# A change to a kernel

A Trainium2 kernel in raw Bass. Each change is traced through the code before it is run; then its result is given, and at the end why.

## The inputs

From the reference program:

~~~python
D_MODEL = 1024
BATCH = 1
SEQ = 512
DEPTH = 1
CTX_LEN = 256
GRID_W = 64
N_SUBLAYERS = 3
D_FF = 2816
FFN_HALF = 0.5
GLA_HEADS = 4
GLA_DK = 64
GLA_DV = 128
GLA_GATE_RANK = 16
GLA_GATE_NORMALIZER = 16.0
HGRN_HEADS = 4
HGRN_DK = 128
HGRN_DV = 128
GLA_QK = GLA_HEADS * GLA_DK
GLA_V = GLA_HEADS * GLA_DV
HGRN_K = HGRN_HEADS * HGRN_DK
HGRN_V = HGRN_HEADS * HGRN_DV
MIX_WIDTH = GLA_V + HGRN_V
IN_SPLITS = (GLA_QK, GLA_QK, GLA_V, GLA_V, GLA_GATE_RANK, GLA_GATE_RANK, HGRN_K, HGRN_K, HGRN_K, HGRN_V, HGRN_V)
IN_WIDTH = sum(IN_SPLITS)
CHUNK = 32
LN_EPS = 1e-5
NORM_EPS = 1e-6
POS_THETA = 10000.0
DN_ALPHA = (2.0 * DEPTH) ** 0.25
DN_BETA = (8.0 * DEPTH) ** -0.25
kernel_name = "hybrid_gla_hgrn2_dit_layer"
_drawn_inputs = setup_inputs
def setup_inputs(seed: int = 0) -> dict:
    key = jax.random.key(seed)
    ks = jax.random.split(key, 24)
    f32 = jnp.float32
    def w(k, shape, fan_in, scale=1.0):
        return jax.random.normal(k, shape, f32) * (scale * fan_in ** -0.5)
    def noise(k, shape, scale):
        return jax.random.normal(k, shape, f32) * scale
    n_mod = 3 * N_SUBLAYERS
    return {
        "x": jax.random.normal(ks[0], (BATCH, SEQ, D_MODEL), f32),
        "c": jax.random.normal(ks[1], (BATCH, D_MODEL), f32),
        "ctx": jax.random.normal(ks[2], (BATCH, CTX_LEN, D_MODEL), f32),
        "c_ctx": jax.random.normal(ks[3], (D_MODEL,), f32),
        "w_ada": w(ks[4], (DEPTH, D_MODEL, n_mod * D_MODEL), D_MODEL, 0.5),
        "b_ada": noise(ks[5], (DEPTH, n_mod * D_MODEL), 0.02),
        "ln_gain": 1.0 + noise(ks[6], (DEPTH, N_SUBLAYERS, D_MODEL), 0.05),
        "ln_bias": noise(ks[7], (DEPTH, N_SUBLAYERS, D_MODEL), 0.02),
        "ffn1_w_in": w(ks[8], (DEPTH, D_MODEL, 2 * D_FF), D_MODEL),
        "ffn1_w_out": w(ks[9], (DEPTH, D_FF, D_MODEL), D_FF, DN_BETA),
        "w_mix_in": w(ks[10], (DEPTH, D_MODEL, IN_WIDTH), D_MODEL),
        "gla_a2_fwd": w(ks[11], (DEPTH, GLA_GATE_RANK, GLA_QK), GLA_GATE_RANK),
        "gla_a2_bwd": w(ks[12], (DEPTH, GLA_GATE_RANK, GLA_QK), GLA_GATE_RANK),
        "gla_a_bias_fwd": noise(ks[13], (DEPTH, GLA_QK), 0.1),
        "gla_a_bias_bwd": noise(ks[14], (DEPTH, GLA_QK), 0.1),
        "hgrn_lb_logits": noise(ks[15], (2, DEPTH + 1, HGRN_K), 0.1),
        "gla_norm_gain": 1.0 + noise(ks[16], (DEPTH, GLA_DV), 0.05),
        "hgrn_norm_gain": 1.0 + noise(ks[17], (DEPTH, HGRN_DV), 0.05),
        "w_mix_out": w(ks[18], (DEPTH, MIX_WIDTH, D_MODEL), MIX_WIDTH, DN_BETA),
        "ffn2_w_in": w(ks[19], (DEPTH, D_MODEL, 2 * D_FF), D_MODEL),
        "ffn2_w_out": w(ks[20], (DEPTH, D_FF, D_MODEL), D_FF, DN_BETA),
    }
def setup_inputs(seed=0):
    import zlib
    import numpy as np
    out = dict(_drawn_inputs(seed))
    spreads = {}
    factors = {'ctx': 7.275,
     'c_ctx': 8.0,
     'b_ada': 5.222,
     'gla_a2_fwd': 3.587,
     'gla_a_bias_fwd': 8.0,
     'gla_a_bias_bwd': 8.0,
     'hgrn_lb_logits': 8.0,
     'gla_norm_gain': 8.0,
     'hgrn_norm_gain': 8.0}
    for name, (base, spread) in spreads.items():
        noise = np.random.default_rng([zlib.crc32(name.encode()), seed]).standard_normal(out[name].shape)
        drawn = base * np.exp(spread * noise) if base else spread * noise
        out[name] = jnp.asarray(drawn.astype(out[name].dtype))
    for name, factor in factors.items():
        out[name] = (out[name] * factor).astype(out[name].dtype)
    return out
~~~

## The kernel

This version passes the check below. Parts that the changes do not touch are left out, as marked.

~~~python
from contextlib import ExitStack
import concourse.bass as bass
from concourse import mybir
F32 = mybir.dt.float32
F32R = mybir.dt.float32r
I32 = mybir.dt.int32
ALU = mybir.AluOpType
ACT = mybir.ActivationFunctionType
P = 128
D = 1024
KT = D // P
FF = 2816
CTX, SEQ = 256, 512
TOK = CTX + SEQ
TT = TOK // 128
TC, TL = CTX // P, SEQ // P
CHUNK = 32
CPT = P // CHUNK
HALF = 64
NH = SEQ // HALF
W = 512
ALPHA = 2.0 ** 0.25
C_GQ, C_GK, C_GV, C_GG, C_LR = 0, 256, 512, 1024, 1536
C_RQ, C_RFF, C_RFB, C_RI, C_RG = 1568, 2080, 2592, 3104, 3616
R_BADA, R_GBIAS, R_LB, R_GAIN, R_C = 0, 72, 76, 92, 94
N_ROWS = 110
SLOT = 8 * 256
ADA_FIRST, ADA_BLOCKS = 8, 36
# ... lines 29 to 56 left out
JOB = {key: i for i, key in enumerate(JOBS)}
# ... lines 58 to 64 left out
def counted(keys):
    return {key: i for i, key in enumerate(keys)}
def out_keys(tag):
    tiles = TC if tag == "C" else TL
    return [(tag, part, half, i) for part in range(len(FFN_PARTS[tag])) for half in range(2) for i in range(tiles)]
Y = counted(out_keys("L1") + out_keys("C") + [("M", p, half, 2 * p + i) for p in range(2) for half in range(2)
                                              for i in range(2)] + out_keys("L2"))
# ... lines 72 to 78 stand in the diff
STAT = counted([("pre", "lat", 0, i) for i in range(TL)] + [("pre", "ctx", 0, i) for i in range(TC)]
               + [("post", "lat", 0, i) for i in range(TL)] + [("pre", "lat", 1, i) for i in range(TL)]
               + [(what, "ctx", 1 if what == "pre" else 0, i) for i in range(TC) for what in ("post", "pre")]
               + [(what, "lat", 2 if what == "pre" else 1, i) for i in range(TL) for what in ("post", "pre")]
# ... lines 83 to 101 left out
def build(nc, t, out):
    with ExitStack() as ctx:
        def sb(name, shape, dt=F32, where=ctx):
            return where.enter_context(nc.sbuf_tensor(name, shape, dt))
        def sem(name):
            return ctx.enter_context(nc.semaphore(name))
        h_hi = sb("h_hi", [P, KT, TOK], F32R)
        h_lo = sb("h_lo", [P, KT, TOK], F32R)
        xl = sb("xl", [P, TL, D])
        ident = sb("ident", [P, P])
        ones = sb("ones", [P, P])
        cols = sb("cols", [P, N_ROWS])
        mods = sb("mods", [P, 72, 2])
        scale1 = sb("scale1", [P, KT, 2])
# ... lines 116 to 118 left out
        c_cols = sb("c_cols", [P, KT, CHUNK])
        quad_sum = sb("quad_sum", [P, 2])
        stats = sb("stats", [P, 12])
        mv = sb("mv", [P, TL + TC, 2])
        std = sb("std", [P, TL + TC])
        rstd = sb("rstd", [P, TL + TC])
        eps_ln = sb("eps_ln", [P, 1])
        eps_rms = sb("eps_rms", [P, 1])
        smask = sb("smask", [P, SEQ], mybir.dt.bfloat16)
# ... lines 128 to 134 left out
        with ExitStack() as s0:
# ... lines 136 to 140 left out
            gate_b = sb("gate_b", [P, D], F32, s0)
            xn = sb("xn", [P, D], F32, s0)
            hfull0 = sb("hfull", [P, KT, P], F32, s0)
            xc = sb("xc", [P, TC, D], F32, s0)
            glu = sb("glu", [P, 2, W], F32, s0)
            ada_block = sb("ada_block", [P, KT, 256], F32, s0)
            ada_row = sb("ada_row", [P, 256], F32, s0)
# ... lines 148 to 163 stand in the diff
                for s in range(2):
                    dst.append(sb(f"half_{kind}{s}", [P, SLOT // 2], dt, s2))
                    beside.append(sb(f"beside_{kind}{s}", [P, SLOT // 2], F32, s2))
            X0, L, K, EX = (b[:, 0:TOK] for b in beside[0:4])
            CS = [b[:, TOK:TOK + CTX] for b in beside[0:2]]
# ... lines 169 to 184 left out
            SQ = sb("squares", [P, SEQ], F32, s2)
        TAIL, TAILU, KINV, QDEC, QST = zip(set0, set1)
        TAILX = [TAIL[d][:, CTX:TOK] for d in range(2)]
# ... lines 188 to 200 stand in the diff
        def tokens_of(tag):
            return (SEQ, CTX) if tag == "C" else (0, SEQ)
        def hidden_of(tag):
            return {"L1": hid_lat, "C": hid_ctx, "L2": hid_last}[tag]
        def h_cols(q):
            what, _, i = list(PRE)[q]
            c0 = (0 if what == "lat" else SEQ) + i * P
            return slice(c0, c0 + P)
# ... lines 209 to 240 left out
        s_quad = sem("quadrant_sum_ready")
        s_const = sem("constants_loaded")
# ... lines 243 to 249 stand in the diff
        s_done = [sem(f"slot{s}_products_done") for s in range(2)]
        s_ada_first = [sem(f"ada_slot{i}_loaded") for i in range(4)]
        s_ada_loaded = sem("ada_loaded")
        s_ada_done = sem("ada_products_done")
        s_ada_out = sem("ada_evacuated")
        s_ada_row = sem("ada_rows_taken")
        s_ada_turned = sem("ada_rows_turned")
        s_cols_ps = sem("cols_turned")
        s_cols = sem("cols_ready")
# ... lines 259 to 261 left out
        s_scale = sem("scale_ready")
        s_stat = sem("stats_ready")
        s_std = sem("std_ready")
        s_xn = sem("xn_ready")
# ... lines 266 to 275 stand in the diff
        s_gate = sem("gate_rows_ready")
        s_xnew = sem("x_updated")
# ... lines 278 to 359 left out
        def _(sp):
            def load(i):
# ... lines 362 to 367 left out
                if key[1:2] == ("in",):
                    tag, _, part, j = key
                    c0 = (sum(FFN_PARTS[tag][:part]) + j) * P
                    src = w2i if tag == "L2" else w1i
                    dst = raw.rearrange("p (k u c) -> p k u c", u=2, c=P)
                    for u in range(2):
                        sp.dma_start(dst[:, :, u, :], src[:, :, u * FF + c0:u * FF + c0 + P]).then_inc(s_loaded[s], 16)
                    return
                if key[1:2] == ("out",):
# ... lines 377 to 379 left out
                    src, c0, width = (w2o if tag == "L2" else w1o), half * W, W
                elif key[0] == "V":
                    src, k0, kk, c0, width = wmi, 4 * key[2], 4, (C_GV, C_RI)[key[1]], W
                elif key[0] == "LR":
                    src, k0, kk, c0, width = wmi, 0, KT, C_LR, 32
                elif key[0] == "mix":
                    src, k0, kk, c0, width = wmi, 0, KT, mix_column(key[1], key[2]), P
                elif key[0] == "early":
                    src, k0, kk, c0, width = wmo, 2 * key[2], 2, key[1] * W, W
                else:
                    src, k0, kk, c0, width = wmo, 4 * key[3], 4, key[2] * W, W
                dst = raw.rearrange("p (k c) -> p k c", c=width)
                mid = (kk + 1) // 2
                for a, b in ((0, mid), (mid, kk)):
                    sp.dma_start(dst[:, a:b, :], src[:, k0 + a:k0 + b, c0:c0 + width]).then_inc(s_loaded[s], 16)
            def gain_bias(s):
                for dst, name in ((gain_b, "ln_gain"), (bias_b, "ln_bias")):
# ... lines 397 to 431 stand in the diff
                if key == ("L2", "in", 0, 6):
                    sp.wait_ge(s_xnew, POST["lat", 1, TL - 1] + 1)
                    gain_bias(2)
            for i in range(TL):
                sp.wait_ge(s_xnew, POST["lat", 2, i] + 1)
                sp.dma_start(out[i * P:(i + 1) * P, :], xl[:, i, :]).then_inc(s_out, 16)
            sp.wait_ge(s_out, 16 * TL)
# ... lines 439 to 454 stand in the diff
                ada(m)
            nc.gpsimd.memset(eps_ln[:, :], 1e-5).then_inc(s_zero, 1)
            nc.gpsimd.memset(eps_rms[:, :], 1e-6).then_inc(s_zero, 1)
            for d in range(2):
                nc.gpsimd.memset(fq[d][:, :], 1.0).then_inc(s_zero, 1)
# ... lines 460 to 471 stand in the diff
            pool.wait_ge(s_smask, 16)
            nc.gpsimd.memset(smask[:, CHUNK::HALF], 1.0).then_inc(s_zero, 1)
            for m in range(ADA_FIRST, ADA_BLOCKS):
                ada(m)
            pool.wait_ge(s_h, PRE["ctx", 1, TC - 1] + 1)
# ... lines 477 to 483 left out
            def plus_one(g, name):
# ... lines 485 to 487 left out
                nc.gpsimd.tensor_scalar(buf, buf, BIG, 1.0, ALU.min, ALU.add).then_inc(s_sc, 1)
# ... lines 489 to 513 left out
        def _(act):
            def wait_done(i):
                act.wait_ge(s_done[i % 2], i // 2 + 1)
            def split_hi(i):
                if i >= len(JOBS):
                    return
                s, n = i % 2, i // 2
                raw, hi, _ = weights(i)
                act.wait_ge(s_loaded[s], 32 * n + 32)
                if n:
                    act.wait_ge(s_done[s], n)
                if JOBS[i][:2] == ("mo", 0):
                    act.wait_ge(s_tailu, n2(len(GROUPS) - 1, 1))
                nc.scalar.activation(hi, raw, ACT.Copy).then_inc(s_hi[s], 1)
            def std_of(what, stream, s, a, b):
                act.wait_ge(s_stat, STAT[what, stream, s, b - 1] + 1)
                c = stat_col(stream, 0)
                nc.scalar.activation(std[:, c + a:c + b], mv[:, c + a:c + b, 1], ACT.Sqrt, bias=eps_ln[:, :]
                                     ).then_inc(s_std, 1)
            def modulate(q):
                what, s, i = list(PRE)[q]
# ... lines 535 to 541 stand in the diff
                                               scale=scale1[:, k, v:v + 1])
                ins.then_inc(s_mod, 1)
            def high_part(q):
                act.wait_ge(s_mod, q + 1)
                nc.scalar.activation(h_hi[:, :, h_cols(q)], hfull0[:, :, :], ACT.Copy).then_inc(s_hhi, 1)
            def gate_rows(n, tiles_before):
# ... lines 548 to 550 left out
                nc.scalar.activation(gate_b[:, :].rearrange("p (a b) -> p a b", b=W), ps[:, b:b + 2, :], ACT.Copy,
                                     scale=1.0 if n == 2 else 0.5).then_inc(s_gate, 1)
            def ffn(tag):
# ... lines 554 to 556 left out
                for part, tiles in enumerate(FFN_PARTS[tag]):
                    for j in range(tiles):
# ... lines 559 to 562 left out
                        nc.scalar.activation(glu[:, j % 2, 0:n], ps[:, 2 * (j % 2), 0:n], ACT.Silu).then_inc(s_silu, 1)
# ... lines 564 to 572 left out
            def between(tag, b):
# ... lines 574 to 581 left out
                if tag == "C":
# ... lines 583 to 586 left out
                    if b in (15, 17, 19, 21):
                        modulate(PRE["lat", 1, (b - 15) // 2])
                    if b in (16, 18, 20, 22):
                        high_part(PRE["lat", 1, (b - 16) // 2])
                    if b == 24:
# ... lines 592 to 597 stand in the diff
                                 cols[:, R_C:R_C + 16].rearrange("p (v k) -> p v k", v=2), ACT.Silu
                                 ).then_inc(s_silu_c, 1)
# ... lines 600 to 633 stand in the diff
                std_of("post", "ctx", 0, i, i + 1)
                std_of("pre", "ctx", 1, i, i + 1)
                modulate(PRE["ctx", 1, i])
                high_part(PRE["ctx", 1, i])
            nc.scalar.preload_act_table_set("natural_log_exp_and_others")
            def v_tile(v, tile):
# ... lines 640 to 644 left out
                nc.scalar.activation(vtok[:, tile, v * W:(v + 1) * W], ps[:, bank, :], ACT.Copy).then_inc(s_vev, 1)
# ... lines 646 to 654 left out
            nc.scalar.activation(lr[:, 0:CTX], ps[0:32, 1, 0:CTX], ACT.Copy).then_inc(s_lr, 1)
# ... lines 656 to 673 left out
            def gla_abs(g, d):
                act.wait_ge(s_z, Z[g, d] + 1)
                act.wait_ge(s_ld, n2(g, d) - 1)
                bias = cols[:, R_GBIAS + 2 * d + g:R_GBIAS + 2 * d + g + 1]
# ... lines 678 to 852 left out
        def _(dve):
            own = [0]
            def link(ins):
                own[0] += 1
                ins.then_inc(s_own, 1)
                dve.wait_ge(s_own, own[0])
            def wait_done(i):
                dve.wait_ge(s_done[i % 2], i // 2 + 1)
            def split_lo(i):
                if i >= len(JOBS):
                    return
                s, n = i % 2, i // 2
                raw, hi, lo = weights(i)
                dve.wait_ge(s_hi[s], n + 1)
                if JOBS[i][:2] == ("mo", 0):
# ... lines 868 to 877 stand in the diff
            def statistics(what, stream, s, i):
                x, c = x_of(stream, i), stat_col(stream, i)
                for h in range(2):
                    ins = nc.vector.bn_stats(stats[:, 6 * h:6 * h + 6], x[:, h * W:(h + 1) * W])
                link(ins)
                nc.vector.bn_aggr(mv[:, c, :], stats[:, :]).then_inc(s_stat, 1)
                dve.wait_ge(s_stat, STAT[what, stream, s, i] + 1)
            def reciprocal_std(what, stream, s, i):
                c = stat_col(stream, i)
                dve.wait_ge(s_std, STD[what, stream, s, i])
                link(nc.vector.reciprocal(rstd[:, c:c + 1], std[:, c:c + 1]))
# ... lines 889 to 899 stand in the diff
                c, x = stat_col(stream, i), x_of(stream, i)
                dve.wait_ge(s_gb, 32 * (s + 1))
                link(nc.vector.scalar_tensor_tensor(out=x, in0=x, scalar=mv[:, c, 0:1], in1=gain_b[:, :],
                                                    op0=ALU.subtract, op1=ALU.mult))
            def post_scale(stream, s, i):
                c, x = stat_col(stream, i), x_of(stream, i)
                reciprocal_std("post", stream, s, i)
                nc.vector.scalar_tensor_tensor(out=x, in0=x, scalar=rstd[:, c:c + 1], in1=bias_b[:, :],
                                               op0=ALU.mult, op1=ALU.add).then_inc(s_xnew, 1)
                dve.wait_ge(s_xnew, POST[stream, s, i] + 1)
            def add_output(key, gate):
# ... lines 911 to 919 left out
                if part == 0 or tag == "M":
                    ins = nc.vector.scalar_tensor_tensor(out=x, in0=x, scalar=ALPHA, in1=bank, op0=ALU.mult, op1=ALU.add)
                else:
# ... lines 923 to 929 stand in the diff
            def ffn(tag, gate):
                c0, n = tokens_of(tag)
# ... lines 932 to 934 left out
                for part, tiles in enumerate(FFN_PARTS[tag]):
                    for j in range(tiles):
# ... lines 937 to 943 left out
                        nc.vector.tensor_tensor(hf, ps[:, 2 * (j % 2) + 1, 0:n], hf, ALU.mult).then_inc(s_hf, 1)
# ... lines 945 to 965 left out
            def between(tag, b):
                if tag == "L1":
                    if b == 3:
                        dve.wait_ge(s_ctx, 32)
# ... lines 970 to 978 left out
                if tag == "C":
                    if 1 <= b <= 4:
                        if b == 1:
                            dve.wait_ge(s_yev, Y["L1", 1, 1, TL - 1] + 1)
# ... lines 983 to 989 left out
                        scale_of(1)
                    if b in (16, 18, 20, 22):
# ... lines 992 to 1010 stand in the diff
            link(ins)
            nc.vector.tensor_copy(amask[:, :, :], tri[:, :, :]).then_inc(s_tri, 1)
            dve.wait_ge(s_lbe, 1)
            link(nc.vector.tensor_tensor(lb1[:, :, :], ex[:, :, 0, :], ex[:, :, 1, :], ALU.add))
# ... lines 1015 to 1051 stand in the diff
                dve.wait_ge(s_yev, Y["C", 0, 1, TC - 1] + 1)
                statistics("post", "ctx", 0, i)
                post_center("ctx", 0, i)
# ... lines 1055 to 1064 left out
            def forget_plus_one(g, d):
                dve.wait_ge(s_e, FG[g, d] + 1)
                nc.vector.tensor_scalar(X0, X0, BIG, 1.0, ALU.min, ALU.add).then_inc(s_e1, 1)
            def forget(g, d):
                n = GROUPS[g][1]
                dve.wait_ge(s_sig, FG[g, d] + 1)
                nc.vector.tensor_scalar(X0, X0, lb1[:, d, n:n + 1], lb[:, d, n:n + 1], ALU.mult, ALU.add).then_inc(s_f, 1)
# ... lines 1072 to 1074 left out
            def gla_min(g, d):
                dve.wait_ge(s_abs, Z[g, d] + 1)
                dve.wait_ge(s_tail, n2(g, d) - 1)
                bias = cols[:, R_GBIAS + 2 * d + g:R_GBIAS + 2 * d + g + 1]
# ... lines 1079 to 1085 left out
            def scans(g, d):
# ... lines 1087 to 1095 left out
                src, dst = (L[:, 1:CTX][:, ::-1], CS[0][:, 0:CTX - 1][:, ::-1]) if d == 0 else (L[:, 0:CTX - 1], CS[1][:, 1:CTX])
# ... lines 1097 to 1142 left out
            def states(g, d):
# ... lines 1144 to 1146 left out
                for step in range(TL):
# ... lines 1148 to 1150 left out
                    else:
                        tile = order(d)[step - 1]
                        ins = nc.vector.scalar_tensor_tensor(out=St[:, step, :], in0=St[:, step - 1, :],
# ... lines 1154 to 1318 left out
        def _(pe):
# ... lines 1320 to 1323 left out
            def ready(i):
                pe.wait_ge(s_lo[i % 2], i // 2 + 1)
            def project(i, width, c, m, cells, k0=0, k1=KT):
                hi, lo = (x.rearrange("p (k c) -> p k c", c=width) for x in weights(i)[1:])
                for bank, a, n, off in cells:
                    for k in range(k0, k1):
                        ins = product(ps[0:m, bank, off:off + n], hi[:, k, c:c + m], lo[:, k, c:c + m],
# ... lines 1331 to 1355 stand in the diff
                                              xn[:, k * P:(k + 1) * P], ident[:, :])
# ... lines 1357 to 1363 stand in the diff
                    ins = nc.tensor.matmul(ps[:, b + k // 4, (k % 4) * P:(k % 4 + 1) * P], column, ident[:, :],
                                           start=True, stop=True)
# ... lines 1366 to 1376 left out
            def hidden(tag, part, j, a, n, last=True):
                i = JOB[tag, "in", part, j]
                c0 = tokens_of(tag)[0]
                ready(i)
                hidden_free(tag, part, j)
                for u in range(2):
                    ins = project(i, 256, u * P, P, [(2 * (j % 2) + u, c0 + a, n, a)])
                    if u == 0 and ada_of(i) is not None:
                        ada(ada_of(i))
                if ada_of(i) is not None:
                    ada_turn(ada_of(i))
                if last:
                    ins.then_inc(s_done[i % 2], 1)
# ... lines 1390 to 1409 left out
                                    if tag == "L1" and part == 0 and tile == 0:
# ... lines 1411 to 1441 left out
            def between(tag, b):
                if tag == "L1":
                    if b in (5, 6):
                        turn(PRE["ctx", 0, b - 5])
                    if b == 8:
                        pe.wait_ge(s_mod, PRE["ctx", 0, TC - 1] + 1)
                        gate_rows(0, 12)
                if tag == "C":
                    if b in (15, 17, 19, 21):
                        turn(PRE["lat", 1, (b - 15) // 2])
                    if b == 24:
                        pe.wait_ge(s_mod, PRE["lat", 1, TL - 1] + 1)
                        gate_rows(1, 12)
# ... lines 1455 to 1478 stand in the diff
            for v in range(2):
                a_b = [JOB["V", v, ab] for ab in range(2)]
                for tiles in (range(TC, TT), range(TC)):
                    for ab, i in enumerate(a_b):
                        hi, lo = (x.rearrange("p (k c) -> p k c", c=W) for x in weights(i)[1:])
                        ready(i)
                        for tile in tiles:
                            bank = tile - TC if tile >= TC else TL + tile
                            if ab == 0:
                                if tile >= TC:
                                    pe.wait_ge(s_h, PRE["lat", 1, TL - 1] + 1)
                                else:
                                    pe.wait_ge(s_h, PRE["ctx", 1, tile] + 1)
# ... lines 1492 to 1504 left out
                                turn(PRE["ctx", 1, 0 if tile == TC else 1])
# ... lines 1506 to 1762 left out
    prow, pcol = position_rows()
# ... lines 1764 to 1768 left out
        "k_smask": np.tile(starts[None, :], (P, 1)).astype(mybir.dt.np(mybir.dt.bfloat16)),
# ... lines 1770 to 1793 left out
~~~

## The check

Each version is built for the chip and then run in the instruction-level simulator with its race detector on. The run must end, and the outputs must be finite and agree with the reference within bounds. A version can fail by a data race, a semaphore race, a deadlock, NaN or inf, wrong values, a read of memory that it has not written, or a refusal by the build. The simulator fills memory that was never written with NaN and refuses most reads of bytes that still belong to an earlier tile.

## Change 1, to the kernel above

~~~diff
--- before.py
+++ after.py
@@ -72,7 +72,7 @@
 LAST_TILE = {"L1": TL - 1, "C": TC - 1, "L2": TL - 1}
 YS = counted([key for key in Y if key[3] != (2 * key[1] + 1 if key[0] == "M" else LAST_TILE[key[0]])])
 HID = counted([(tag, part, j) for tag in ("L1", "C", "L2") for part, n in enumerate(FFN_PARTS[tag]) for j in range(n)])
-PRE = counted([("lat", 0, i) for i in range(TL)] + [("ctx", 0, i) for i in range(TC)] + [("lat", 1, i) for i in range(TL)]
+PRE = counted([("ctx", 0, i) for i in range(TC)] + [("lat", 1, i) for i in range(TL)]
               + [("ctx", 1, i) for i in range(TC)] + [("lat", 2, i) for i in range(TL)])
 POST = counted([("lat", 0, i) for i in range(TL)] + [("ctx", 0, i) for i in range(TC)]
                + [("lat", s, i) for s in (1, 2) for i in range(TL)])
@@ -148,16 +148,19 @@
             with ExitStack() as s1:
                 ada_slots = [ada_block] + [sb(f"ada_block{i}", [P, KT, 256], F32, s1) for i in range(1, 4)]
                 rows = sb("rows", [P, P], F32, s1)
-                prow = [sb(f"prow{i}", [P, W], F32, s1) for i in range(TL)]
+                prow = sb("prow", [8, W], F32, s1)
                 pcol = sb("pcol", [P, W], F32, s1)
                 tri = sb("tri", [P, 2, P], F32, s1)
+                xnT = sb("xnT", [P, KT, SEQ], F32, s1)
             with ExitStack() as s1:
                 hid_lat = [sb(f"hid_{x}_lat", [P, 11, W], F32R, s1) for x in ("hi", "lo")]
             with ExitStack() as s1:
                 hid_ctx = [sb(f"hid_{x}_ctx", [P, 22, CTX], F32R, s1) for x in ("hi", "lo")]
             with ExitStack() as s1:
                 hid_last = [sb(f"hid_{x}_last", [P, 11, W], F32R, s1) for x in ("hi", "lo")]
-        hfull1 = glu[:, :, :].rearrange("p a (b c) -> p (a b) c", c=P)
+        mod_k = hfull0[:, :, :].rearrange("p (a b) c -> p a (b c)", a=2)
+        first_row = glu[:, 0, :]
+        spread = gate_b[0:8, 0:SEQ]
         with ExitStack() as s2:
             v_raw, v_hi, v_lo, beside = [], [], [], []
             for kind, (dst, dt) in (("raw", (v_raw, F32)), ("hi", (v_hi, F32R)), ("lo", (v_lo, F32R))):
@@ -188,13 +191,14 @@
         ps = ctx.enter_context(nc.psum_tensor("ps", [P, 8, W], F32))
         ada_row_ps = ps[:, 7, 0:256]
         ada_ps = ps[:, 7, 256:260].rearrange("p (a b) -> p a b", b=2)
+        first_row_ps = [ps[:, b, 0:256] for b in (7, 4)]
+        first_ada_ps = ps[:, 5, 0:8].rearrange("p (u a b) -> p u a b", u=2, b=2)
+        cols_ps = ps[:, 4, 256:256 + N_ROWS]
         def x_of(what, i):
             return xl[:, i, :] if what == "lat" else xc[:, i, :]
         def stat_col(what, i):
             return i if what == "lat" else TL + i
         def turn_banks(q):
-            if q == 1:
-                return 4, 3
             return (5, 6) if q < PRE["ctx", 1, 0] else (6, 7)
         def ada_slot(m):
             return ada_slots[m % 4 if m < ADA_FIRST else 0]
@@ -243,7 +247,20 @@
         s_x = [sem(f"x{i}_loaded") for i in range(TL)]
         s_smask = sem("scan_mask_loaded")
         s_ctx = sem("context_loaded")
-        s_pos = sem("positions_added")
+        s_pos = sem("position_columns_added")
+        s_prow = sem("position_rows_loaded")
+        s_pcol = sem("position_columns_loaded")
+        s_ones = sem("ones_loaded")
+        s_spread = sem("row_spreader_ready")
+        s_posps = sem("position_rows_spread")
+        s_fxn = sem("first_tokens_normalized")
+        s_fturned = sem("first_tokens_turned")
+        s_xnT = sem("first_turned_tokens_taken")
+        s_fada = sem("first_ada_products_done")
+        s_frow = sem("first_ada_rows_taken")
+        s_fpair = sem("first_ada_pair_turned")
+        s_fout = sem("first_ada_pair_evacuated")
+        s_hk = sem("first_h_tile_ready")
         s_loaded = [sem(f"slot{s}_loaded") for s in range(2)]
         s_hi = [sem(f"slot{s}_hi_ready") for s in range(2)]
         s_lo = [sem(f"slot{s}_lo_ready") for s in range(2)]
@@ -266,10 +283,9 @@
         s_turned = sem("x_turned")
         s_mod = sem("modulated")
         s_hhi = sem("h_hi_ready")
-        s_fmod = sem("h_first_tiles_modulated")
+        s_fmod = sem("first_h_tile_modulated")
         s_lbd = sem("lb_differences_ready")
-        s_fhi = sem("h_first_tiles_hi_ready")
-        s_first = sem("h_first_half_ready")
+        s_fhi = sem("first_h_tile_hi_ready")
         s_h = sem("h_ready")
         s_gb = sem("gain_bias_loaded")
         s_gate_ps = sem("gate_rows_made")
@@ -397,35 +413,25 @@
                     sp.dma_start(dst[:, :], t[name][s:s + 1, :].broadcast_to([P, D])).then_inc(s_gb, 16)
             def tokens(i):
                 sp.dma_start(xl[:, i, :], t["x"][i * P:(i + 1) * P, :]).then_inc(s_x[i], 16)
-                for r in range(2):
-                    sp.dma_start(prow[i][r * 64:(r + 1) * 64, :],
-                                 t["k_prow"][2 * i + r:2 * i + r + 1, :].broadcast_to([64, W])).then_inc(s_x[i], 16)
-            sp.dma_start(rows[R_C:R_C + 8, :], t["c"]).then_inc(s_const, 16)
-            sp.dma_start(rows[R_C + 8:R_C + 16, :], t["c_ctx"]).then_inc(s_const, 16)
-            sp.dma_start(rows[R_BADA:R_BADA + 72, :], t["b_ada"]).then_inc(s_const, 16)
-            sp.dma_start(rows[R_GBIAS:R_GBIAS + 2, :], t["gla_a_bias_fwd"]).then_inc(s_const, 16)
-            sp.dma_start(rows[R_GBIAS + 2:R_GBIAS + 4, :], t["gla_a_bias_bwd"]).then_inc(s_const, 16)
-            sp.dma_start(rows[R_LB:R_LB + 16, :], t["hgrn_lb_logits"]).then_inc(s_const, 16)
-            sp.dma_start(rows[R_GAIN:R_GAIN + 1, :], t["gla_norm_gain"]).then_inc(s_const, 16)
-            sp.dma_start(rows[R_GAIN + 1:R_GAIN + 2, :], t["hgrn_norm_gain"]).then_inc(s_const, 16)
-            sp.dma_start(ident[:, :], t["k_ident"]).then_inc(s_const, 16)
-            sp.dma_start(ones[:, :], t["k_ones"]).then_inc(s_const, 16)
-            sp.dma_start(pcol[:, :], t["k_pcol"]).then_inc(s_x[0], 16)
             tokens(0)
-            tokens(1)
+            sp.dma_start(pcol[:, :], t["k_pcol"]).then_inc(s_pcol, 16)
+            for i in range(1, TL):
+                tokens(i)
             load(0)
             load(1)
-            for i in range(2, TL):
-                tokens(i)
-            for i in range(TC):
-                sp.dma_start(xc[:, i, :], t["ctx"][i * P:(i + 1) * P, :]).then_inc(s_ctx, 16)
-            sp.dma_start(smask[:, :], t["k_smask"][:, 0:SEQ]).then_inc(s_smask, 16)
-            gain_bias(0)
+            sp.dma_start(ones[:, :], t["k_ones"]).then_inc(s_ones, 16)
+            for m in range(4):
+                sp.wait_ge(s_ada_first[m], 32)
             for i in range(2, len(JOBS)):
                 key = JOBS[i]
                 if key[0] == "mo" and key[1] == 0:
                     sp.wait_ge(s_ex, n2(len(GROUPS) - 1, 1))
                 load(i)
+                if i == 3:
+                    for j in range(TC):
+                        sp.dma_start(xc[:, j, :], t["ctx"][j * P:(j + 1) * P, :]).then_inc(s_ctx, 16)
+                    sp.dma_start(smask[:, :], t["k_smask"][:, 0:SEQ]).then_inc(s_smask, 16)
+                    gain_bias(0)
                 if key == ("mo", 0, 1, 1):
                     sp.wait_ge(s_o, ATT[len(GROUPS) - 1, 0, KT - 1] + 1)
                     gain_bias(1)
@@ -439,16 +445,16 @@
         @block.gpsimd
         def _(pool):
             def ada(m):
-                if m >= ADA_FIRST:
-                    pool.wait_ge(s_ada_done, m)
+                if m > ADA_FIRST:
+                    pool.wait_ge(s_ada_done, m - ADA_FIRST)
                 elif m >= 4:
-                    pool.wait_ge(s_ada_done, m - 3)
+                    pool.wait_ge(s_fada, m - 3 if m < ADA_FIRST else ADA_FIRST)
                 b = ADA_SEQ[m]
                 pool.dma_start(ada_slot(m)[:, :, :], wad[:, :, b * 256:(b + 1) * 256]
                                ).then_inc(s_ada_first[m % 4] if m < ADA_FIRST else s_ada_loaded, 16)
             def positions(i):
-                pool.wait_ge(s_x[i], 64 if i == 0 else 48)
-                nc.gpsimd.tensor_tensor(xl[:, i, 0:W], xl[:, i, 0:W], prow[i][:, :], ALU.add)
+                pool.wait_ge(s_x[i], 16)
+                pool.wait_ge(s_pcol, 16)
                 nc.gpsimd.tensor_tensor(xl[:, i, W:D], xl[:, i, W:D], pcol[:, :], ALU.add).then_inc(s_pos, 1)
             nc.gpsimd.memset(c_cols[:, :, :], 0.0).then_inc(s_czero, 1)
             for m in range(4):
@@ -460,12 +466,10 @@
                 nc.gpsimd.memset(fu[d][:, :], 1.0).then_inc(s_zero, 1)
                 nc.gpsimd.memset(dn[d][:, :], 0.0).then_inc(s_zero, 1)
                 nc.gpsimd.memset(a2[d][:, :], 0.0).then_inc(s_a2z, 1)
-            positions(0)
-            positions(1)
+            for i in range(TL):
+                positions(i)
             for m in range(4, ADA_FIRST):
                 ada(m)
-            for i in range(2, TL):
-                positions(i)
             pool.wait_ge(s_a2z, 2)
             pool.dma_start(a2[0][0:16, :], t["gla_a2_fwd"]).then_inc(s_a2, 16)
             pool.dma_start(a2[1][16:32, :], t["gla_a2_bwd"]).then_inc(s_a2, 16)
@@ -535,7 +539,10 @@
                 v = 1 if what == "ctx" else 0
                 act.wait_ge(s_scale, 4 + s)
                 act.wait_ge(s_turned, q + 1)
-                act.wait_ge(s_h, q)
+                if q:
+                    act.wait_ge(s_h, q)
+                else:
+                    act.wait_ge(s_hk, KT)
                 for k in range(KT):
                     ins = nc.scalar.activation(hfull0[:, k, :], ps[:, turn_banks(q)[k // 4], (k % 4) * P:(k % 4 + 1) * P],
                                                ACT.Identity, bias=mods[:, (3 * s + 1) * KT + k, v:v + 1],
@@ -592,6 +599,12 @@
                         gate_rows(1, Y["L1", 1, 1, TL - 1] + 1)
                 if tag == "L2" and b == 8:
                     gate_rows(3, Y["M", 1, 1, 3] + 1)
+            act.dma_start(ident[:, :], t["k_ident"]).then_inc(s_const, 16)
+            for row, n, name in ((R_C, 8, "c"), (R_C + 8, 8, "c_ctx"), (R_BADA, 72, "b_ada"), (R_GBIAS, 2, "gla_a_bias_fwd"),
+                                 (R_GBIAS + 2, 2, "gla_a_bias_bwd"), (R_LB, 16, "hgrn_lb_logits"),
+                                 (R_GAIN, 1, "gla_norm_gain"), (R_GAIN + 1, 1, "hgrn_norm_gain")):
+                act.dma_start(rows[row:row + n, :], t[name]).then_inc(s_const, 16)
+            act.dma_start(prow[:, :], t["k_prow"]).then_inc(s_prow, 16)
             act.wait_ge(s_cols, 1)
             act.wait_ge(s_czero, 1)
             nc.scalar.activation(c_cols[:, :, 0:2].rearrange("p k v -> p v k"),
@@ -600,34 +613,29 @@
             act.wait_ge(s_lbd, 1)
             nc.scalar.activation(small[:, 16:32], small[:, 16:32], ACT.Exp).then_inc(s_lbe, 1)
             act.wait_ge(s_zero, 8)
-            std_of("pre", "lat", 0, 0, 1)
-            std_of("pre", "lat", 0, 1, 2)
-            split_hi(0)
-            split_hi(1)
-            std_of("pre", "lat", 0, 2, 3)
-            std_of("pre", "lat", 0, 3, 4)
-            act.wait_ge(s_turned, 2)
+            def take_turned(i):
+                act.wait_ge(s_fturned, i + 1)
+                nc.scalar.activation(xnT[:, :, i * P:(i + 1) * P], ps[:, 5:7, :].rearrange("p a (b c) -> p (a b) c", c=P),
+                                     ACT.Copy).then_inc(s_xnT, 1)
+            for i in range(TL):
+                std_of("pre", "lat", 0, i, i + 1)
+                if i >= 2:
+                    take_turned(i - 2)
+            take_turned(TL - 2)
+            take_turned(TL - 1)
+            act.wait_ge(s_xnT, TL)
             for pair in range(4):
-                act.wait_ge(s_ada_out, 2 * pair + 2)
                 act.wait_ge(s_scale, pair + 1)
-                for q, dst in enumerate((hfull0, hfull1)):
-                    for k in (2 * pair, 2 * pair + 1):
-                        ins = nc.scalar.activation(dst[:, k, :],
-                                                   ps[:, turn_banks(q)[k // 4], (k % 4) * P:(k % 4 + 1) * P],
-                                                   ACT.Identity, bias=mods[:, KT + k, 0:1], scale=scale1[:, k, 0:1])
-                    ins.then_inc(s_mod if pair == 3 else s_fmod, 1)
-                if pair % 2:
-                    a = 4 * (pair // 2)
-                    for q, src in enumerate((hfull0, hfull1)):
-                        if pair == 1:
-                            act.wait_ge(s_fmod, 3 + q)
-                        else:
-                            act.wait_ge(s_mod, q + 1)
-                        nc.scalar.activation(h_hi[:, a:a + 4, h_cols(q)], src[:, a:a + 4, :], ACT.Copy
-                                             ).then_inc(s_fhi, 1)
-            for q in (2, 3):
-                modulate(q)
-                high_part(q)
+                for k in (2 * pair, 2 * pair + 1):
+                    if k >= 2:
+                        act.wait_ge(s_hk, k - 1)
+                    nc.scalar.activation(mod_k[:, k % 2, :], xnT[:, k, :], ACT.Identity, bias=mods[:, KT + k, 0:1],
+                                         scale=scale1[:, k, 0:1]).then_inc(s_fmod, 1)
+                for k in (2 * pair, 2 * pair + 1):
+                    act.wait_ge(s_fmod, k + 1)
+                    nc.scalar.activation(h_hi[:, k, 0:SEQ], mod_k[:, k % 2, :], ACT.Copy).then_inc(s_fhi, 1)
+                if pair < 2:
+                    split_hi(pair)
             ffn("L1")
             ffn("C")
             for i in range(TC):
@@ -868,10 +876,10 @@
                     dve.wait_ge(s_tailu, n2(len(GROUPS) - 1, 1))
                 nc.vector.tensor_tensor(lo, raw, hi.bitcast(F32), ALU.subtract).then_inc(s_lo[s], 1)
             def ada_take(m):
-                dve.wait_ge(s_ada_done, m + 1)
+                dve.wait_ge(s_ada_done, m + 1 - ADA_FIRST)
                 nc.vector.tensor_copy(ada_row[:, :], ada_row_ps).then_inc(s_ada_row, 1)
             def ada_out(m):
-                dve.wait_ge(s_ada_turned, m + 1)
+                dve.wait_ge(s_ada_turned, m + 1 - ADA_FIRST)
                 b = ADA_SEQ[m]
                 bias = cols[:, 2 * b:2 * b + 2].unsqueeze(2).to_broadcast([P, 2, 2])
                 nc.vector.tensor_tensor(mods[:, 2 * b:2 * b + 2, :], ada_ps, bias, ALU.add).then_inc(s_ada_out, 1)
@@ -889,11 +897,14 @@
             def normalize(stream, s, i):
                 q, c, x = PRE[stream, s, i], stat_col(stream, i), x_of(stream, i)
                 reciprocal_std("pre", stream, s, i)
-                dve.wait_ge(s_turned, q)
+                if q:
+                    dve.wait_ge(s_turned, q)
+                else:
+                    dve.wait_ge(s_fturned, TL)
                 nc.vector.tensor_scalar(xn[:, :], x, mv[:, c, 0:1], rstd[:, c:c + 1], ALU.subtract, ALU.mult
                                         ).then_inc(s_xn, 1)
             def low_part(q):
-                dve.wait_ge(s_hhi, q - 1)
+                dve.wait_ge(s_hhi, q + 1)
                 nc.vector.tensor_tensor(h_lo[:, :, h_cols(q)], hfull0[:, :, :], h_hi[:, :, h_cols(q)].bitcast(F32),
                                         ALU.subtract).then_inc(s_h, 1)
             def post_center(stream, s, i):
@@ -923,7 +934,7 @@
                     ins = nc.vector.tensor_tensor(x, x, bank, ALU.add)
                 ins.then_inc(s_yev, 1)
             def scale_of(s):
-                dve.wait_ge(s_ada_out, (8, 20, 32)[s])
+                dve.wait_ge(s_ada_out, (0, 12, 24)[s])
                 dve.wait_ge(s_mod, (0, PRE["ctx", 0, TC - 1] + 1, PRE["ctx", 1, TC - 1] + 1)[s])
                 nc.vector.tensor_scalar(scale1[:, :, :], mods[:, 24 * s:24 * s + 8, :], 1.0, None,
                                         ALU.add).then_inc(s_scale, 1)
@@ -992,19 +1003,64 @@
                         low_part(PRE["lat", 1, (b - 16) // 2])
                     if b in (14, 16, 18, 20):
                         normalize("lat", 1, (b - 14) // 2)
-            dve.wait_ge(s_const, 16 * 10)
+            dve.wait_ge(s_const, 16 * 9)
+            nc.vector.tensor_copy(spread.rearrange("p (a b) -> p a b", b=64),
+                                  ident[0:8, 0:8].unsqueeze(2).to_broadcast([8, 8, 64])).then_inc(s_spread, 1)
             link(nc.vector.tensor_tensor(quad_sum[:, :], ident[:, 0:2], ident[:, CHUNK:CHUNK + 2], ALU.add))
             link(nc.vector.tensor_tensor(quad_sum[:, :], quad_sum[:, :], ident[:, 2 * CHUNK:2 * CHUNK + 2], ALU.add))
             nc.vector.tensor_tensor(quad_sum[:, :], quad_sum[:, :], ident[:, 3 * CHUNK:3 * CHUNK + 2],
                                     ALU.add).then_inc(s_quad, 1)
             dve.wait_ge(s_cols_ps, 1)
-            nc.vector.tensor_copy(cols[:, :], ps[:, 0, 0:N_ROWS]).then_inc(s_cols, 1)
+            nc.vector.tensor_copy(cols[:, :], cols_ps).then_inc(s_cols, 1)
             dve.wait_ge(s_cols, 1)
             lg = cols[:, R_LB:R_LB + 16].rearrange("p (d l h) -> p d l h", d=2, l=2)
             ex = small[:, 16:32].rearrange("p (d l h) -> p d l h", d=2, l=2)
             link(nc.vector.tensor_tensor(lb[:, :, :], lg[:, :, 0, :], lg[:, :, 1, :], ALU.max))
             nc.vector.tensor_tensor(ex[:, :, 0, :], lg[:, :, 0, :], lb[:, :, :], ALU.subtract)
             nc.vector.tensor_tensor(ex[:, :, 1, :], lg[:, :, 1, :], lb[:, :, :], ALU.subtract).then_inc(s_lbd, 1)
+            def first_statistics(i):
+                dve.wait_ge(s_x[i], 16)
+                dve.wait_ge(s_posps, i + 1)
+                link(nc.vector.tensor_tensor(xl[:, i, 0:W], ps[:, i, :], xl[:, i, 0:W], ALU.add))
+                dve.wait_ge(s_pos, i + 1)
+                statistics("pre", "lat", 0, i)
+            def first_normalize(i):
+                reciprocal_std("pre", "lat", 0, i)
+                if i:
+                    dve.wait_ge(s_fturned, i)
+                nc.vector.tensor_scalar(xn[:, :], xl[:, i, :], mv[:, i, 0:1], rstd[:, i:i + 1], ALU.subtract, ALU.mult
+                                        ).then_inc(s_fxn, 1)
+            def first_modulation(pair):
+                for m in (2 * pair, 2 * pair + 1):
+                    dve.wait_ge(s_fada, m + 1)
+                    if pair:
+                        dve.wait_ge(s_fpair, pair)
+                    nc.vector.tensor_copy(first_row[:, (m % 2) * 256:(m % 2 + 1) * 256], first_row_ps[m % 2]
+                                          ).then_inc(s_frow, 1)
+                dve.wait_ge(s_fpair, pair + 1)
+                dst = mods[:, 0:16, :].rearrange("p (u b j) v -> p u b j v", u=2, b=4)[:, :, pair, :, :]
+                bias = cols[:, 0:16].rearrange("p (u b j) -> p u b j", u=2, b=4)[:, :, pair, :]
+                nc.vector.tensor_tensor(dst, first_ada_ps, bias.unsqueeze(3).to_broadcast([P, 2, 2, 2]), ALU.add
+                                        ).then_inc(s_fout, 1)
+                dve.wait_ge(s_fout, pair + 1)
+                nc.vector.tensor_scalar(scale1[:, 2 * pair:2 * pair + 2, :], mods[:, 2 * pair:2 * pair + 2, :], 1.0, None,
+                                        ALU.add).then_inc(s_scale, 1)
+            def first_low(k):
+                dve.wait_ge(s_fhi, k + 1)
+                nc.vector.tensor_tensor(h_lo[:, k, 0:SEQ], mod_k[:, k % 2, :], h_hi[:, k, 0:SEQ].bitcast(F32), ALU.subtract
+                                        ).then_inc(s_hk, 1)
+            first_statistics(0)
+            for i in range(1, TL):
+                first_statistics(i)
+                first_normalize(i - 1)
+            first_normalize(TL - 1)
+            for pair in range(4):
+                first_modulation(pair)
+                first_low(2 * pair)
+                first_low(2 * pair + 1)
+                if pair < 2:
+                    split_lo(pair)
+            dve.wait_ge(s_ones, 16)
             for d in range(2):
                 src, dst = (ident[:, :], tri[:, d, :]) if d == 0 else (ident[:, ::-1], tri[:, d, ::-1])
                 ins = nc.vector.tensor_tensor_scan(dst, ones[:, :], src, 0.0, ALU.mult, ALU.add)
@@ -1015,37 +1071,6 @@
             link(nc.vector.reciprocal(lb1[:, :, :], lb1[:, :, :]))
             link(nc.vector.tensor_tensor(lb[:, :, :], ex[:, :, 0, :], lb1[:, :, :], ALU.mult))
             link(nc.vector.tensor_scalar(lb1[:, :, :], lb[:, :, :], -1.0, 1.0, ALU.mult, ALU.add))
-            def first_scale(pair):
-                dve.wait_ge(s_ada_out, 2 * pair + 1)
-                nc.vector.tensor_scalar(scale1[:, 2 * pair:2 * pair + 2, :], mods[:, 2 * pair:2 * pair + 2, :], 1.0, None,
-                                        ALU.add).then_inc(s_scale, 1)
-            dve.wait_ge(s_pos, 1)
-            statistics("pre", "lat", 0, 0)
-            normalize("lat", 0, 0)
-            for pair in range(4):
-                ada_take(2 * pair)
-                ada_out(2 * pair)
-                first_scale(pair)
-                if pair < 3:
-                    dve.wait_ge(s_pos, pair + 2)
-                    statistics("pre", "lat", 0, pair + 1)
-                if pair == 1:
-                    normalize("lat", 0, 1)
-                if pair == 2:
-                    split_lo(0)
-                    split_lo(1)
-                    normalize("lat", 0, 2)
-                ada_take(2 * pair + 1)
-                ada_out(2 * pair + 1)
-            for a in (0, 4):
-                for q, src in enumerate((hfull0, hfull1)):
-                    dve.wait_ge(s_fhi, 2 * (a // 4) + q + 1)
-                    nc.vector.tensor_tensor(h_lo[:, a:a + 4, h_cols(q)], src[:, a:a + 4, :],
-                                            h_hi[:, a:a + 4, h_cols(q)].bitcast(F32), ALU.subtract
-                                            ).then_inc(s_h if a else s_first, 1)
-            normalize("lat", 0, 3)
-            low_part(2)
-            low_part(3)
             ffn("L1", ("lat", 0))
             ffn("C", ("ctx", 0))
             for i in range(TC):
@@ -1331,25 +1356,25 @@
                                       h_hi[:, k, a:a + n], h_lo[:, k, a:a + n], k == 0, k == KT - 1)
                 return ins
             def ada(m):
-                if m < ADA_FIRST:
-                    pe.wait_ge(s_ada_first[m % 4], 16 * (m // 4 + 1))
-                else:
-                    pe.wait_ge(s_ada_loaded, 16 * (m - ADA_FIRST + 1))
-                pe.wait_ge(s_ada_out, m)
+                pe.wait_ge(s_ada_loaded, 16 * (m - ADA_FIRST + 1))
+                if m > ADA_FIRST:
+                    pe.wait_ge(s_ada_out, m - ADA_FIRST)
+                else:
+                    pe.wait_ge(s_frow, ADA_FIRST)
                 for k in range(KT):
                     q0 = (k % CPT) * CHUNK
                     ins = nc.tensor.matmul(ada_row_ps[q0:q0 + CHUNK, :], c_cols[:, k, :], ada_slot(m)[:, k, :],
                                            start=k < CPT, stop=k >= KT - CPT)
                 ins.then_inc(s_ada_done, 1)
             def ada_turn(m):
-                pe.wait_ge(s_ada_row, m + 1)
+                pe.wait_ge(s_ada_row, m + 1 - ADA_FIRST)
                 for j in range(2):
                     ins = nc.tensor.matmul(ada_ps[:, j, :], ada_row[:, j * P:(j + 1) * P], quad_sum[:, :],
                                            start=True, stop=True)
                 ins.then_inc(s_ada_turned, 1)
             def turn(q):
                 pe.wait_ge(s_xn, q + 1)
-                if q > 1:
+                if q:
                     pe.wait_ge(s_mod, q)
                 for k in range(KT):
                     ins = nc.tensor.transpose(ps[:, turn_banks(q)[k // 4], (k % 4) * P:(k % 4 + 1) * P],
@@ -1357,7 +1382,7 @@
                 ins.then_inc(s_turned, 1)
             def gate_rows(n, blocks):
                 s, v = ((0, 0), (0, 1), (1, 0), (2, 0))[n]
-                pe.wait_ge(s_ada_out, blocks)
+                pe.wait_ge(s_ada_out, blocks - ADA_FIRST)
                 b = (5, 5, 4, 6)[n]
                 for k in range(KT):
                     column = mods[:, (3 * s + 2) * KT + k, v:v + 1].to_broadcast([P, P])
@@ -1455,24 +1480,62 @@
                 if tag == "L2" and b == 8:
                     pe.wait_ge(s_mod, PRE["lat", 2, TL - 1] + 1)
                     gate_rows(3, 36)
-            pe.wait_ge(s_const, 16 * 10)
-            nc.tensor.transpose(ps[:, 0, 0:N_ROWS], rows[0:N_ROWS, :], ident[0:N_ROWS, 0:N_ROWS]).then_inc(s_cols_ps, 1)
+            def first_ada(m):
+                pe.wait_ge(s_ada_first[m % 4], 16 * (m // 4 + 1))
+                if m >= 2:
+                    pe.wait_ge(s_frow, m - 1)
+                for k in range(KT):
+                    q0 = (k % CPT) * CHUNK
+                    ins = nc.tensor.matmul(first_row_ps[m % 2][q0:q0 + CHUNK, :], c_cols[:, k, :], ada_slot(m)[:, k, :],
+                                           start=k < CPT, stop=k >= KT - CPT)
+                ins.then_inc(s_fada, 1)
+            def first_pair_turn(pair):
+                pe.wait_ge(s_frow, 2 * pair + 2)
+                pe.wait_ge(s_xnT, TL)
+                if pair:
+                    pe.wait_ge(s_fout, pair)
+                for u in range(2):
+                    for j in range(2):
+                        c = 256 * u + j * P
+                        ins = nc.tensor.matmul(first_ada_ps[:, u, j, :], first_row[:, c:c + P], quad_sum[:, :],
+                                               start=True, stop=True)
+                ins.then_inc(s_fpair, 1)
+            def first_turn(i):
+                pe.wait_ge(s_fxn, i + 1)
+                if i:
+                    pe.wait_ge(s_xnT, i)
+                for k in range(KT):
+                    ins = nc.tensor.transpose(ps[:, 5 + k // 4, (k % 4) * P:(k % 4 + 1) * P], xn[:, k * P:(k + 1) * P],
+                                              ident[:, :])
+                ins.then_inc(s_fturned, 1)
+            def first_products(pair):
+                pe.wait_ge(s_hk, 2 * pair + 2)
+                for j in range(2):
+                    i = JOB["L1", "in", 0, j]
+                    ready(i)
+                    for u in range(2):
+                        ins = project(i, 256, u * P, P, [(2 * j + u, 0, SEQ, 0)], 2 * pair, 2 * pair + 2)
+                    if pair == 3:
+                        ins.then_inc(s_done[i % 2], 1)
+            pe.wait_ge(s_const, 16 * 9)
+            nc.tensor.transpose(cols_ps, rows[0:N_ROWS, :], ident[0:N_ROWS, 0:N_ROWS]).then_inc(s_cols_ps, 1)
+            pe.wait_ge(s_prow, 16)
+            pe.wait_ge(s_spread, 1)
+            for i in range(TL):
+                nc.tensor.matmul(ps[:, i, :], spread[:, i * P:(i + 1) * P], prow[:, :], start=True, stop=True).then_inc(s_posps, 1)
             pe.wait_ge(s_silu_c, 1)
             pe.wait_ge(s_quad, 1)
-            for m in range(ADA_FIRST):
-                ada(m)
-                ada_turn(m)
-                if m in (1, 3):
-                    turn(m // 2)
-            pe.wait_ge(s_first, 2)
-            pe.wait_ge(s_h, 2)
-            hidden("L1", 0, 0, 0, 256, False)
-            turn(2)
-            hidden("L1", 0, 1, 0, 256, False)
-            turn(3)
-            pe.wait_ge(s_h, TL)
-            hidden("L1", 0, 0, 256, 256)
-            hidden("L1", 0, 1, 256, 256)
+            for i in range(TL):
+                first_turn(i)
+                if i < 2:
+                    first_ada(i)
+            first_pair_turn(0)
+            for pair in range(1, 4):
+                first_ada(2 * pair)
+                first_ada(2 * pair + 1)
+                first_pair_turn(pair)
+                first_products(pair - 1)
+            first_products(3)
             ffn("L1")
             pe.wait_ge(s_h, PRE["ctx", 0, TC - 1] + 1)
             ffn("C")
~~~

### Trace

1. The hunks, in order.
- `PRE` loses the four `("lat", 0, i)` keys: ctx0 = 0,1; lat1 = 2..5; ctx1 = 6,7; lat2 = 8..11.
- Inner `s1` scope: `prow` becomes [8, W], `xnT` [P, KT, SEQ] is added; views `mod_k` (hfull0), `first_row` (glu), `spread` (gate_b[0:8]).
- PSUM views: `first_row_ps` in banks 7 and 4, `first_ada_ps` in bank 5, `cols_ps` in bank 4; `turn_banks` loses the q == 1 case.
- New semaphores.
- SP: constants leave; waits on `s_ada_first`; xc, smask, `gain_bias(0)` move behind `load(3)`.
- Pool: `ada` waits on `s_fada`; `positions` adds only `pcol`.
- ACT: constant DMAs, `modulate(0)` waits `s_hk`, `take_turned`, per-k modulation.
- DVE: ada counts shift by 8; `spread`; `first_*` helpers; `tri` moves later.
- PE: ada counts shift; spread matmuls into banks 0..3; `first_ada`, `first_pair_turn`, `first_turn`, `first_products`.

2. Space and lifetimes in `s1`. Before: four `prow` of 2 KiB. After: 2 KiB plus `xnT` 16 KiB, growth 10 KiB. Scope total: 24576 + 512 + 2048 + 2048 + 1024 + 16384 = 46592 bytes, against `hid_lat` 2·11·512·4 = 45056. The peak rises by 1536 bytes; the full total cannot be formed because lines 128 to 140 are left out. `tri` lies at about offset 29184, under `hid_lat[1]`; its scans precede `ffn("L1")` on DVE, and the `hid` writes are in lines left out.

3. Shifted counts. `s_const`: ident plus eight rows = 144 = `16 * 9` on DVE and PE. `s_hhi`: formerly `high_part` started at q = 2 and `low_part` waited q − 1; now it starts at q = 0 and waits q + 1. `scale_of` (8, 20, 32) − 8 = (0, 12, 24). `gate_rows(0, 12)` waits 4, which is `ada_out(11)`. `s_scale` gets four increments from `first_modulation`, matching `4 + s`. The counts agree.

4. Does SP's `wait_ge(s_ada_first[m], 32)` close a cycle? It needs ada 4..7 loaded. Pool `ada(4)` waits `s_fada` ≥ 1, `ada(7)` ≥ 4. PE `first_ada(3)` needs `s_frow` ≥ 2, from `first_modulation(0)`, which needs only x, pcol, prow and constants, all issued before the SP wait. `first_products` needs jobs 0 and 1 and `load(0)`, `load(1)` precede it. No cycle here.

5. PE/ACT/DVE start. PE: `first_turn(0)` needs `s_fxn` 1; DVE runs stats 0, stats 1, normalize 0. ACT runs std 0, 1, 2, then `take_turned(0)`. std 2 needs `first_statistics(2)`, which follows normalize 0 only. Normalize 1 waits `s_fturned` 1. PE `first_turn(1)` waits `s_xnT` 1. std 3 needs stats 3, after normalize 1. Each wait is met upstream. Pair loop: `mod_k[k % 2]` for k = 2 waits `s_hk` 1 = `first_low(0)`; k = 7 waits 6 = `first_low(5)`. `first_products(0)` waits `s_hk` 2 and `ready(0)`, `ready(1)`; `split_lo(1)` follows `first_modulation(1)`, whose `s_fpair` 2 comes before it in PE order. The chain runs through.

6. Banks 0..3. Spread matmuls write, DVE reads after `s_posps`, and `first_products` waits `s_hk`, raised by DVE after the linked adds. `spread[a, 64·b+c] = ident[a, b]` puts token t on row t // 64, as the old broadcast did. Groups in banks 0..3 stay open over four pairs, with `start` only at k == 0 in `project`, and other groups use banks 4, 5, 7.

7. Banks 5, 6. `first_turn(i)` waits `s_xnT` i; `first_pair_turn` waits `s_xnT` 4 and `s_fout` pair. `turn(0)` later waits `s_xn` 1, raised by DVE after every `first_modulation`. Ordered.

8. Bank 4. `first_ada(1)` writes columns 0:256 after `first_turn(1)` waited `s_fxn` 2, which DVE raises after waiting `s_cols`. `first_ada(3)` waits `s_frow` 2, the copy of m = 1. `first_ada(2)` waits `s_frow` 1 for bank 7. While DVE reads bank 4 for m = 1, PE writes bank 7 or 5; while DVE reads bank 7 for m = 2, PE writes bank 4. Banks differ each time.

9. Bank 7 handover. `ada(8)` waits `s_frow` 8; `ada_take(8)` waits `s_ada_done` 1; `ada(9)` waits `s_ada_out` 1. Pool `ada(8)` reloads slot 0 after `s_fada` 8; `ada(9)` waits `s_ada_done` 1. Slot 0's last first-phase read is m = 4, covered.

10. `first_row` in `glu[:, 0, :]`. DVE rewrites after `s_fpair` pair. The first `Silu` into `glu[:, 0]` follows `s_done` from `first_products(3)`, after `first_pair_turn(3)`. Matmuls complete in program order per the Trainium skill, TensorE: Matmul & The Clock Gate. Closed.

11. `mods`: `dst` places m = 2·pair at columns 2·pair.. and m = 2·pair+1 at 8 + 2·pair... The old code took the scale after `ada_out(2 * pair)` and bias `KT + k` after the odd block, so `ADA_SEQ` alternates the same way. `scale1` waits `s_fout`; ACT's `s_scale` wait covers the bias too.

12. `gate_b` as `spread`: written later by ACT `gate_rows(0)` after PE's gate matmuls, which follow the spread matmuls. `hfull0`: `modulate(0)` waits `s_hk` 8. `xn`: `normalize(q=0)` waits `s_fturned` 4. All three hold.

13. Removed waits. PE and ACT no longer learn that `ones` is loaded through `s_const`; DVE waits `s_ones` 16 before `ffn("L1")`, and any PE use of `ones` in the mixer comes after DVE signals; those lines are left out. `gain_bias(0)`, `xc`, `smask` have their own waits (`s_gb`, `s_ctx` at b == 3, `s_smask`). Pool blocks on `s_smask` before `ada(8)`; `load(2)`, `load(3)` wait only on early slot consumption, and smask follows `load(3)`. `load(3)` needs slot 1's raw freed by `split_lo(1)` or `s_done`, neither needing `ada(8)` on the printed lines.

14. Aliasing of `xnT`, `prow`, `pcol`, ada slots with `hid_lat`. ACT's last `xnT` read (k = 7) is ordered by `s_fmod` → `s_fhi` → `s_hk` → `first_products(3)`. `rows` is read by the first transpose. The `tri` scan and `amask` copy now sit close to the first `hid` write; `tri` at 29184..30208 is in `hid_lat[1]` row 3 (22528 + 3·2048 = 28672), which `split_lo` naming suggests DVE writes, behind its own linked waits.

15. Operands. `take_turned` reads two banks in one ACT instruction: dims [8, 128] within a partition, legal per the Trainium skill, Advanced Engine Details and Errata. The DVE adds take one PSUM input. The spread matmul is K = 8, fp32, N = 512.

16. Weighing. No printed line gives a certain fault. Possible ones are the 1536-byte growth and the `tri`/`hid_lat` overlap, both resting on omitted lines. The riskiest new access is `first_ada` writing bank 4 beside DVE's reads, closed by `pe.wait_ge(s_frow, m - 1)` and the `s_fxn` wait. The forecast is a pass.

Verdict before the run: it passes the check (chance of passing: 62 in 100).

### Result

The version passed the check. It also gave the right result on a Trainium2 chip.

## Why change 1 passed

A near version failed with a data race:

~~~text
PsumBankConflict: PSUM bank conflict (core 0): DVE READ(ps) and the earlier PE WRITE(ps) both use PSUM bank 7, partitions 0-31, and nothing orders them: the earlier instruction is PE instruction #70 and engine DVE is only synchronized with PE instructions through #65.
Prior Instruction I-4375 :  PE Matmult out=[dt.float32@ps_set+3840:[[4096, 32], [1, 256]]] in=[dt.float32@ada_block3_set+1024:[[2048, 128], [1, 256]], dt.float32@c_cols_set+128:[[256, 128], [1, 32]]] start_tensor_calc=False stop_tensor_calc=True tile_size=(128, 32) tile_position=(0, 0) 
[cut]
~~~

From that version to this one:

~~~diff
--- before.py
+++ after.py
@@ -192,6 +192,6 @@
         ada_row_ps = ps[:, 7, 0:256]
         ada_ps = ps[:, 7, 256:260].rearrange("p (a b) -> p a b", b=2)
-        first_row_ps = [ps[:, 7, i * 256:(i + 1) * 256] for i in range(2)]
-        first_ada_ps = ps[:, 4, 0:8].rearrange("p (u a b) -> p u a b", u=2, b=2)
+        first_row_ps = [ps[:, b, 0:256] for b in (7, 4)]
+        first_ada_ps = ps[:, 5, 0:8].rearrange("p (u a b) -> p u a b", u=2, b=2)
         cols_ps = ps[:, 4, 256:256 + N_ROWS]
         def x_of(what, i):
@@ -1492,4 +1492,5 @@
             def first_pair_turn(pair):
                 pe.wait_ge(s_frow, 2 * pair + 2)
+                pe.wait_ge(s_xnT, TL)
                 if pair:
                     pe.wait_ge(s_fout, pair)
~~~

The tightest place was PSUM during the first ada pairs. PE issues `first_ada(2 * pair)` and `first_ada(2 * pair + 1)` back to back in pairs 1 to 3, and besides its own load the second waits only for `s_frow` ≥ m − 1, the copy of block m − 2. DVE copies `first_row_ps[0]` after `s_fada` ≥ m + 1 for the even block, so that copy overlaps the odd block's matmuls. The line that keeps it right is `first_row_ps = [ps[:, b, 0:256] for b in (7, 4)]`.

The near version put both rows in halves of bank 7. The message names a PE matmul from `ada_block3`, slot `m % 4` = 3, with output offset 3840 = 7·512 + 256, the upper half of bank 7. It is instruction #70, and DVE is synchronized only through #65, the end of m = 2: one transpose, four spread matmuls, 32 turn transposes, 24 ada matmuls and four pair-turn matmuls make 65, so the block is m = 3. That makes #70 the fifth matmul, k = 4: `q0` = 0, `start=False`, `stop=True`, as printed. The rule comes from the Trainium skill, PSUM — Partial Sum Buffer: two engines on one bank × quadrant collide even at disjoint columns, with an error status and wrong reads. The message agrees.

Giving bank 4 to the odd row moved `first_ada_ps` to bank 5, which `take_turned` reads. `pe.wait_ge(s_xnT, TL)` orders that.

The trace in hindsight. The forecast was right. Step 8 decided it: while DVE copies bank 7 for m = 2, PE writes bank 4, exactly the pairing that failed in the near version. Step 7 closed the bank 5 move with `s_xnT` 4. One clause of step 8 is false: while DVE reads bank 4 for m = 1, PE cannot write bank 7, since `first_ada(2)` follows `first_pair_turn(0)`, which waits for that copy; PE can at most be in `first_turn(3)`, on banks 5 and 6, so the conclusion stands. Step 4 left Pool's ada blocks 0 and 1 out of what `first_modulation(0)` needs; their loads do not wait on SP.

The result settles the 1536-byte growth of step 2 (the build accepted it) and the `tri`/`hid_lat` overlap of step 14 (no race reported, right result on the chip). Steps 2, 10, 13 and 14 rested on left-out lines, step 11 on an inferred `ADA_SEQ`, and step 14's DVE writer on a guess from naming. Step 16 put the main risk on bank 4; the deciding line was the bank split itself.

To carry over. When a change double-buffers a PSUM result so that PE writes one copy while DVE or ACT reads the other on the same partitions, check that the copies sit in different banks, not different columns of one bank. Then check every tenant displaced by the new bank choice for a wait on that bank's last reader.
